# A change to a kernel

A Trainium2 kernel in raw Bass. Each change is traced through the code before it is run; then its result is given, and at the end why.

## The inputs

From the reference program:

~~~python
D_MODEL = 1024
BATCH = 1
SEQ = 256
DEPTH = 1
HG_HEADS = 4
HG_DK = 128
HG_DV = 128
HG_KEY_WIDTH = HG_HEADS * HG_DK
HG_WIDTH = HG_HEADS * HG_DV
HG_CHUNK = 64
MB_HEADS = 8
MB_DH = 64
MB_WIDTH = MB_HEADS * MB_DH
MB_BLOCK = 256
MB_TOPK = 3
MB_QCHUNK = 16
REL_BUCKETS = 32
REL_MAX_DIST = 128
N_GROUPS = 4
EXPERTS_PER_GROUP = 8
N_EXPERTS = N_GROUPS * EXPERTS_PER_GROUP
TOP_K = 2
EXPERT_HIDDEN = 512
MOE_BLOCK = 128
DN_ALPHA = (2.0 * DEPTH) ** 0.25
DN_BETA = (8.0 * DEPTH) ** -0.25
NORM_EPS = 1e-5
IN_SIZES = (HG_KEY_WIDTH, HG_KEY_WIDTH, HG_WIDTH, HG_WIDTH, MB_WIDTH, MB_WIDTH, MB_WIDTH, D_MODEL, D_MODEL)
IN_COLS = sum(IN_SIZES)
DEPTH_2 = 2
FOX_HEADS = 8
FOX_HEAD_DIM = 64
DIFF_HEADS = 4
DIFF_HEAD_DIM = 64
DIFF_V_DIM = 2 * DIFF_HEAD_DIM
FOX_WIDTH = FOX_HEADS * FOX_HEAD_DIM
DIFF_WIDTH = DIFF_HEADS * DIFF_V_DIM
MIX_WIDTH = FOX_WIDTH + DIFF_WIDTH
D_FF = 2816
Q_BLOCK = 128
ROPE_THETA = 10000.0
FFN_RES_WEIGHT = 0.5
IN_COLS_2 = int(sum(IN_SPLITS))
def setup_inputs(seed=0):
    out = dict(first_inputs(seed))
    for name, value in second_inputs(seed + 1).items():
        if name != "x":
            out[name + "_2"] = value
    return out
def setup_inputs(seed=0):
    import zlib
    import numpy as np
    out = dict(_drawn_inputs(seed))
    spreads = {}
    factors = {'lb_logits': 3.875,
     'hg_norm_g': 2.798,
     'rel_bias': 3.114,
     'b_group': 4.058,
     'b_expert': 4.35,
     'ffn1_norm_2': 4.287,
     'lambda_q1_2': 4.528,
     'diff_subln_2': 17.005,
     'ffn2_norm_2': 5.815,
     'final_norm_2': 7.493,
     'mix_norm_2': 2.973,
     'lambda_q2_2': 3.714,
     'lambda_k2_2': 3.305}
    for name, (base, spread) in spreads.items():
        noise = np.random.default_rng([zlib.crc32(name.encode()), seed]).standard_normal(out[name].shape)
        drawn = base * np.exp(spread * noise) if base else spread * noise
        out[name] = __import__('jax').numpy.asarray(drawn.astype(out[name].dtype))
    for name, factor in factors.items():
        out[name] = (out[name] * factor).astype(out[name].dtype)
    return out
~~~

## The kernel

This version passes the check below. Parts that the changes do not touch are left out, as marked.

~~~python
import math
from contextlib import ExitStack
import numpy as np
import concourse.bass as bass
from concourse import mybir
F32 = mybir.dt.float32
F32R = mybir.dt.float32r
I32 = mybir.dt.int32
ALU = mybir.AluOpType
ACT = mybir.ActivationFunctionType
AX = mybir.AxisListType
P = 128
T = 256
TT = T // P
# ... lines 15 to 25 left out
EXPERTS = GROUPS * PER_GROUP
# ... lines 27 to 71 left out
CONSTS = {"ident": P, "ones": P, "tri": P, "tri_strict": P, "band": SUB * SUB,
# ... lines 73 to 77 left out
LAYER_PARAMS = {"ffn1": 8, "mix": 8, "ffn2": 8, "subln": 1, "lam": 4}
ROWS = {"b_router": ROUTED}
def offsets(widths):
    at, out = 0, {}
    for name, width in widths.items():
        out[name] = (at, width)
        at += width
    return out, at
PAIRS = KB // 2
BLOCK_ORDER = [*range(0, 8), *range(12, 20), *range(8, 12), *range(20, T_BLOCKS)]
V_ORDER = (2, 3, 0, 1)
V_FIRST = 6
FIRST_V_UNIT = 9
def projection_units():
    blocks = [("t", i) for i in range(0, T_BLOCKS, 2)]
    return blocks[:FIRST_V_UNIT] + [("v", i) for i in range(V_SLOTS)] + blocks[FIRST_V_UNIT:]
def kind_count(u, kind):
    return sum(what == kind for what, _ in projection_units()[:u + 1])
def unit_bank(u):
    return u % 4 if u < 8 else u % 2
def slot_of_block(i):
    n = i // 3
    return n if n < V_FIRST else n + V_SLOTS
def quarter_at(n):
    return 4 + n // 4, n % 4
BAND_AT = [quarter_at(n) for n in (4, 5, 9, 10, 13, 15, 16, 18, 19, 24, 25, 28, 31, 32, 35, 36)]
AB_AT, OUT_AT = 16, 64
MOE_RING = (0, 1, 6, 7, 5, 3, 4, 2)
EXPERT_SETS = 3
AREA_FULL = (0, 2, 1, 3)
ROUNDS = EXPERTS // EXPERT_SETS
LAST_EXPERTS = EXPERTS % EXPERT_SETS
FIRST_FULL = [len(range(i, FIRST_SLOTS, FIRST_RAW)) if i < FIRST_RAW else 1 for i in range(len(PLACES))]
LAYER_FULL = [n + (ROUNDS if i < EXPERT_SLOTS else 0) for i, n in enumerate(FIRST_FULL)]
THIRDS = 3
FIRST_UNREAD = 8
THIRD = SLOT // THIRDS
FIRST_SPLIT = FIRST_SLOTS + 2 * (THIRDS - 1)
FIRST_H = KB + PAIRS + 2 + KB
class Chain:
    def __init__(self, eng, sem):
        self.eng, self.sem, self.n = eng, sem, 0
    def __call__(self, instruction):
        instruction.then_inc(self.sem, 1)
        self.n += 1
        self.eng.wait_ge(self.sem, self.n)
    def mark(self, instruction):
        instruction.then_inc(self.sem, 1)
        self.n += 1
    def wait(self):
        self.eng.wait_ge(self.sem, self.n)
    def restart(self):
        if self.n:
            self.eng.wait_ge(self.sem, self.n)
            self.eng.sem_clear(self.sem)
            self.n = 0
def program(nc, x_in, first_w, moe_w, layer_w, consts_in, late_in, iota_in, params_in, rows_in, b_v_in, out):
    ctx = ExitStack()
    with ctx:
        def sb(name, shape, dt=F32):
            return ctx.enter_context(nc.sbuf_tensor(name, shape, dt))
        def overlaid(name, shape, before, parts, after):
            with nc.sbuf_tensor(name, shape, F32) as first:
                pass
            if before:
                sb(f"{name}_before", [P, before])
            later = [sb(part, [P, *s], F32R) for part, s in parts.items()]
            if after:
                sb(f"{name}_after", [P, after])
            return first, *later
        sems = {}
        def S(name):
            if name not in sems:
                sems[name] = ctx.enter_context(nc.semaphore(name))
            return sems[name]
        c_at, c_n = offsets(CONSTS)
        late_at, late_n = offsets(LATE)
        p_at, p_n = offsets(PARAMS)
        l_at, l_n = offsets(LAYER_PARAMS)
        r_at, r_n = offsets(ROWS)
# ... lines 158 to 165 stand in the diff
        h_t = sb("h_t", [P, KB, T])
        sq = sb("sq", [P, KB, T])
        stat = sb("stat", [P, 4, T])
        vtok, hid_vtok = overlaid("vtok", [P, TT, D], 0, {"hid_vtok": (4, 2, T)}, 0)
        probs, hid_probs = overlaid("probs", [P, 4, TT, T], 0, {"hid_probs": (4, 2, T)}, 0)
# ... lines 171 to 181 stand in the diff
        r_tok = sb("r_tok", [P, TT])
        AREA = 13824
        SPLIT = 2 * (KB + 3) * T
        area, hi_front, skip_front, lo_front, hi_back, lo_back, _, h_split, hid_own = overlaid(
            "area", [P, AREA], 0,
            {"hi_front": (4, T), "skip_front": (8, T), "lo_front": (4, T), "hi_back": (4, T), "lo_back": (4, T),
             "skip_back": (AREA - SPLIT - 24 * T,),
             "h_split": (2, KB, T), "hid_own": (3, 2, T)}, 0)
        h_hi, h_lo = h_split[:, 0], h_split[:, 1]
        def carve(sizes, limit=AREA):
            at, got = 0, {}
            for name, shape in sizes.items():
                n = math.prod(shape)
                v = area[:, at:at + n]
                if len(shape) > 1:
                    names = "abcd"[:len(shape)]
                    v = v.rearrange(f"p ({' '.join(names)}) -> p {' '.join(names)}", **dict(zip(names, shape)))
                got[name] = v
                at += n
            assert at <= limit, at
            return got
        one = carve({"q": (4, T), "f": (4, T), "g": (4, T), "k": (4, T), "mq": (4, T), "mk": (4, T),
                     "grow": (4, T), "gates_mid": (4, T), "x_hi_end": (4, T), "bias": (MB_HEADS, LOCAL),
                     "gates": (8, T)})
        q_hg, f_hg, g_hg, k_hg = one["q"], one["f"], one["g"], one["k"]
        mq, mk, grow, bias = one["mq"], one["mk"], one["grow"], one["bias"]
        b_v = one["gates"][:, 0:4, :].rearrange("p a t -> p (a t)")
        band_p = h_t[:, :, :].rearrange("p (r h) t -> p r h t", r=2)
        attended = sq[:, 4:8, :]
        band_rows = stat[:, 0, :]
        hg_scores = h_t[:, 0:6, :].rearrange("p n t -> p (n t)").rearrange("p (h n t) -> p h n t", h=4, n=3)
        wide = h_t[:, :, :].rearrange("p n (d t) -> p n d t", d=SUB)
        bias_row = probs_t[0:8, 0, :, :].rearrange("p a t -> p (a t)")
        AREA_SLOTS = EXPERT_SLOTS * SLOT
        iota, picked = area[:, AREA_SLOTS:AREA_SLOTS + WINDOWS * P], area[:, AREA_SLOTS + WINDOWS * P:AREA_SLOTS + 10 * P]\
            .rearrange("p (s n) -> p s n", s=2)
        after_sums = sq[:, :, :].rearrange("p k t -> p (k t)")
        share, picked_t, y = (after_sums[:, i * T:(i + 1) * T].rearrange("p (s n) -> p s n", s=2) for i in range(3))
        share_t = after_sums[:, 3 * T:4 * T]
        two = {n: after_sums[:, 4 * T + i * P:4 * T + (i + 1) * P] for i, n in enumerate(("sg", "hid", "hid_t"))}
        pick = after_sums[:, 6 * T:6 * T + TT * WIN].rearrange("p (j n) -> p j n", j=TT)
        router_g = probs_t[:, :, :, :].rearrange("p u j t -> p (u j t)")[:, 0:KB * ROUTED]\
            .rearrange("p (k n) -> p k n", k=KB)
        router_parts = probs_t[:, :, :, :].rearrange("p u j t -> p (u j t)")[:, KB * ROUTED:2 * KB * ROUTED]\
            .rearrange("p (k n) -> p k n", k=KB)
        router_b = probs_t[:, :, :, :].rearrange("p u j t -> p (u j t)")[:, 2 * KB * ROUTED:(2 * KB + 1) * ROUTED]
        routing = probs[:, 0:2, :, :].rearrange("p r a t -> p (r a t)")
        counts_t = probs[0:EXPERTS, 2, :, :].rearrange("p a t -> p (a t)")
        three = carve({"qk": (16, T), "od": (4, T), "ncum": (T,), "ffn": (4, T),
                       "late": (late_n,)}, AREA - SPLIT)
        qk, od, ncum = three["qk"], three["od"], three["ncum"]
        partner = h_t
        forget_masks = (h_t[:, 0:6, :].rearrange("p n t -> p (n t)").rearrange("p (h k) -> p h k", k=3 * P),
                        area[:, AREA - 6 * T:AREA].rearrange("p (h k) -> p h k", k=3 * P))
        gate_pair = three["ffn"].rearrange("p (n s) t -> p n s t", n=2)
        pair_t = (probs_t[:, :, :, :].rearrange("p u j t -> p u (j t)"),
                  three["ffn"].rearrange("p (u j) t -> p u (j t)", u=2))
        scratch = nc.dram_tensor("bias_rows_dram", [8, 2 * T], F32, kind="Internal").ap()
        forget_rows = nc.dram_tensor("forget_rows_dram", [8, T], F32, kind="Internal").ap()
        copies = nc.dram_tensor("bias_copies_dram", [P, MB_HEADS * 2 * T], F32, kind="Internal").ap()
        bank = ctx.enter_context(nc.psum_tensor("bank", [P, 8, 512], F32))
        ps = [bank[:, i, :] for i in range(8)]
        ring_full = [S(f"ring_full{i}") for i in range(RING)]
        partner_landed = [S("even_partner_landed"), S("odd_partner_landed")]
        def gate_rows(b):
            return one["gates"][:, b, :] if b < 8 else one["gates_mid"][:, b - 8, :] if b < 12 else f_hg[:, b - 12, :]
        def wide_hi(k):
            return lo_last[:, 0, (8 + k) * T:(9 + k) * T] if k < 4 else h_hi[:, k - 4, :]
        def wide_lo(k):
            return lo_last[:, 0, k * T:(k + 1) * T]
        def ab_hi(k):
            return hi_front[:, k, :] if k < 4 else hi_back[:, k - 4, :]
        def ab_lo(k):
            return lo_front[:, k, :] if k < 4 else lo_back[:, k - 4, :]
        def first_raw(n):
            return ring[:, PLACES[n % FIRST_RAW], :]
        def first_lo(n):
            place = PLACES[n % FIRST_RAW]
            return lo_first[:, place, :] if place < 2 else lo_last[:, place - 5, :]
        def first_hi(n):
# ... lines 262 to 385 left out
        ones, ident = const("ones"), const("ident")
# ... lines 387 to 553 left out
        def _(pe):
# ... lines 555 to 562 left out
            def second_norm_sums():
                keep_clock(7)
                pe.wait_ge(S("folded"), 3)
                for b in range(2):
                    last = pe.matmul(half(0, 0), ones, h_t[:, b, :], start=b == 0, stop=b == 1)
# ... lines 568 to 573 left out
                keep_clock(1)
                for i in range(2):
                    pe.wait_ge(S("folded"), 4 + i)
                    for k in (4 + 2 * i, 5 + 2 * i):
                        for j in range(TT):
                            last = pe.matmul(ps[1][:, j:j + 1], h_t[:, k, j * P:(j + 1) * P], ones[:, 0:1],
# ... lines 580 to 588 left out
                pe.matmul(ps[6][:, 0:1], ones, bias_sum, start=True, stop=True).then_inc(S("sum_ready"), 1)
            def keep_clock(n, bank=3):
                for _ in range(n):
                    pe.matmul(half(bank, 0), ident, consts[:, 0:T], start=True, stop=True)
# ... lines 593 to 670 left out
            def hg_sums():
                pe.wait_ge(S("hg_sq_ready"), 1)
                for n in range(HG_HEADS * TT):
                    last = pe.matmul(ps[3][:, n:n + 1], sq[:, n // 2, n % 2 * P:(n % 2 + 1) * P], ones[:, 0:1],
# ... lines 675 to 786 left out
            unit_read(pe, FIRST_UNITS - 1)
            pe.wait_ge(S("lo_a_ready"), first_split(AB_AT))
            pe.wait_ge(S("h_ready"), KB + PAIRS)
            for j in range(3):
                ab_side(j, 1)
            pe.wait_ge(S("h_ready"), KB + PAIRS + 2)
            for j in range(3):
                ab_side(j, 0).then_inc(S("ab_done"), 1)
            for j in range(3, KB):
                if j % 3 == 0:
                    pe.wait_ge(S("lo_a_ready"), first_split(AB_AT + j // 3))
                if j >= 4:
                    pe.wait_ge(S("mixed_ready"), j - 3)
                ab_side(j, 0)
                ab_side(j, 1).then_inc(S("ab_done"), 1)
            def out_block(j, k):
                i = OUT_AT + j * KB
                n, at = AB_AT + i // PER_SLOT, (i % PER_SLOT + k) * P
                return product(half(4 + j // 2, j % 2), first_hi(n)[:, at:at + P], first_lo(n)[:, at:at + P],
                               wide_hi(k), wide_lo(k), k == 0 and j % 2 == 0, k == KB - 1, skip_group_check=True)
            for k in range(KB - 1):
                pe.wait_ge(S("h_ready"), FIRST_H - KB + k + 1)
                out_block(0, k)
            pe.wait_ge(S("lo_a_ready"), first_split(AB_AT + 3))
            for k in range(KB - 1):
                out_block(1, k)
            pe.wait_ge(S("h_ready"), FIRST_H)
            out_block(0, KB - 1).then_inc(S("slot_used"), 1)
            out_block(1, KB - 1).then_inc(S("wide_done"), 1)
            for j in range(2, KB):
                if j == 4:
                    pe.wait_ge(S("lo_a_ready"), first_split(AB_AT + 4))
                elif j == 7:
                    pe.wait_ge(S("lo_a_ready"), first_split(AB_AT + 5))
                for k in range(KB):
                    last = out_block(j, k)
                if j % 2:
                    last.then_inc(S("wide_done"), 1)
                elif j == 6:
                    last.then_inc(S("slot_used"), 1)
            pe.wait_ge(S("x_by_pool"), 1)
            pe.matmul(half(0, 0), ones, h_t[:, 0, :], start=True, stop=False)
            pe.wait_ge(S("x_updates"), PAIRS - 1)
            pe.matmul(ps[3][:, 400:400 + ROUTED], ones, router_b, start=True, stop=False)
            pe.matmul(ps[3][:, 400:400 + ROUTED], ones[0:1, :], row("b_router", 0, ROUTED), start=False, stop=True)\
                .then_inc(S("logits_done"), 1)
            pe.wait_ge(S("x_updates"), PAIRS)
            pe.matmul(half(0, 0), ones, x_t[:, KB - 2, :], start=False, stop=False)
            pe.matmul(half(0, 0), ones, x_t[:, KB - 1, :], start=False, stop=True).then_inc(S("sum_ready"), 1)
            keep_clock(2, 1)
            def logits_of(p):
                pe.wait_ge(S("centred"), p + 1)
                for k in (2 * p, 2 * p + 1):
                    for j in range(TT):
                        m = pe.matmul(ps[2][:, j * ROUTED:(j + 1) * ROUTED], x_t[:, k, j * P:(j + 1) * P],
                                      router_g[:, k, :], start=k == j == 0, stop=k == KB - 1, skip_group_check=True)
                return m
            def squares_summed(i):
                pe.wait_ge(S("folded"), i + 1)
                for k in (4 * i, 4 * i + 1):
                    for j in range(TT):
                        m = pe.matmul(ps[1][:, j:j + 1], sq[:, k, j * P:(j + 1) * P], ones[:, 0:1],
                                      start=k == j == 0, stop=k == 5, skip_group_check=True)
                return m
            logits_of(0)
            logits_of(1)
            keep_clock(1, 1)
            squares_summed(0)
            logits_of(2)
            squares_summed(1).then_inc(S("sum_ready"), 1)
            logits_of(3).then_inc(S("logits_done"), 1)
            pe.wait_ge(S("router_in"), 4)
            pe.wait_ge(S("scaled"), 4)
            spread_factor(1, 1)
            for j in range(TT):
                for k in range(KB):
                    last = pe.transpose(ps[4 + 2 * j + k // 4][:, k % 4 * P:(k % 4 + 1) * P],
                                        h_t[:, k, j * P:(j + 1) * P], ident)
            last.then_inc(S("x_tok_done"), 1)
            keep_clock(3, 0)
# ... lines 867 to 879 stand in the diff
                      start=True, stop=True)
            pe.matmul(ps[2][:, 192:192 + EXPERTS], counts_t[:, P:2 * P], few, start=True, stop=True)\
                .then_inc(S("starts_done"), 1)
            x_tok = vtok
            def combine(start, told=None):
                for side in range(2):
                    for g in range(GROUP):
                        rows_of = slice(WIN * g, WIN * (g + 1))
                        m = pe.matmul(half(4 + g, side), y[rows_of, side, :], share_t[rows_of, :],
                                      start=start and side == 0, stop=True, skip_group_check=True)
                        if told and side:
                            m.then_inc(S(told), 1)
            def expert_weights(n0, at, turn):
                m = n0 + at // SLOT
                if at % SLOT < D:
                    pe.wait_ge(moe_full[m], moe_fills(m) + 16 + 16 * turn)
                    settled(pe)
                return moe_slot(m)[:, at % SLOT:at % SLOT + D]
            pe.wait_ge(S("x_tok_ready"), 1)
            pe.wait_ge(S("combine_zero"), 1)
            combine(True)
            keep_clock(3, 0)
            pe.wait_ge(S("meta_ready"), 1)
            def expert(turn, held):
                packed = pe.value_load(meta[0:1, bass.ds(EXPERT_SETS * turn + held, 1)], min_val=1,
                                       max_val=16 * (EXPERTS + ASSIGNED // WIN) + WINDOWS)
                before, passes = packed // 16, packed % 16
                n0 = EXPERT_SLOTS * held
                with pe.Fori(0, passes) as w:
                    pe.wait_ge(S("share_t_ready"), before + w + 1)
                    pe.wait_ge(S("select_ready"), before + w + 1)
                    settled(pe)
                    for j in range(TT):
                        for g in range(GROUP):
                            m = pe.matmul(ps[2][WIN * g:WIN * (g + 1), 0:T], pick[:, j, :],
                                          x_tok[:, j, T * g:T * (g + 1)], start=j == 0, stop=j == TT - 1)
                    m.then_inc(S("picked_done"), 1)
                    pe.wait_ge(S("picked_ready"), before + w + 1)
                    settled(pe)
                    for side in range(2):
                        m = pe.transpose(ps[1][:, P * (1 + side):P * (2 + side)], picked[:, side, :], ident)
                    m.then_inc(S("picked_turned"), 1)
                    pe.wait_ge(S("picked_t_ready"), before + w + 1)
                    settled(pe)
                    for k in range(KB):
                        weights = expert_weights(n0, k * D, turn)
                        tokens = picked_t[:, k % 2, k // 2 * WIN:(k // 2 + 1) * WIN]
                        for g in range(GROUP):
                            m = pe.matmul(ps[0][WIN * g:WIN * (g + 1), 0:T], tokens, weights[:, T * g:T * (g + 1)],
                                          start=k == 0, stop=k == KB - 1)
                        if k == 2:
                            m.then_inc(S("expert_slot0_used"), 1)
                        elif k == 5:
                            m.then_inc(S("expert_slot1_used"), 1)
                    m.then_inc(S("up_done"), 1)
                    pe.wait_ge(S("y_ready"), before + w + 1)
                    settled(pe)
                    combine(False)
                    for j in range(TT):
                        m = pe.transpose(ps[2][:, T + j * P:T + (j + 1) * P], share[:, j, :], ident)
                    m.then_inc(S("share_turned"), 1)
                    pe.wait_ge(S("hid_ready"), before + w + 1)
                    settled(pe)
                    pe.transpose(ps[1][:, 0:P], two["hid"], ident).then_inc(S("hid_turned"), 1)
                    pe.wait_ge(S("hid_t_ready"), before + w + 1)
                    settled(pe)
                    for k in range(4):
                        weights = expert_weights(n0, (KB + k) * D, turn)
                        tokens = two["hid_t"][:, k * WIN:(k + 1) * WIN]
                        for g in range(GROUP):
                            m = pe.matmul(ps[3][WIN * g:WIN * (g + 1), 0:T], tokens, weights[:, T * g:T * (g + 1)],
                                          start=k == 0, stop=k == 3)
                        if k == 0:
                            m.then_inc(S("expert_slot2_used"), 1)
                    m.then_inc(S("down_done"), 1)
            with pe.Fori(0, ROUNDS) as turn:
                for held in range(EXPERT_SETS):
                    expert(turn, held)
            for held in range(LAST_EXPERTS):
                expert(ROUNDS, held)
# ... lines 960 to 962 left out
            def norm_sum(value):
                pe.wait_ge(S("sq_summed"), value - 1)
                pe.matmul(half(norm_bank(value), 0), ones, sq[:, 0, :], start=True, stop=True).then_inc(S("sum_ready"), 1)
# ... lines 966 to 970 left out
            def last_sums(p):
                pe.wait_ge(S("sq_ready"), PAIRS * (1 + 3 * LAYERS) + p + 1)
                for k in (2 * p, 2 * p + 1):
                    if k == KB - 1:
                        pe.wait_ge(S("sq_ready"), PAIRS * (2 + 3 * LAYERS) + 1)
                    for j in range(TT):
                        m = pe.matmul(ps[0][:, j:j + 1], sq[:, k, j * P:(j + 1) * P], ones[:, 0:1],
# ... lines 978 to 1035 left out
            def mixer(layer):
# ... lines 1037 to 1069 left out
                def factor_per_token():
                    pe.wait_ge(S("r_ready"), layer + 1)
                    for j in range(TT):
                        m = pe.matmul(ps[5][:, j:j + 1], stat[0:1, 3, j * P:(j + 1) * P], ones[0:1, 0:1],
                                      start=True, stop=True)
                    m.then_inc(S("r_turned"), 1)
                def lam_sum():
                    pe.wait_ge(S("lam_ready"), layer + 1)
                    pe.wait_ge(S("r_tok_ready"), layer + 1)
                    pe.matmul(ps[5][:, 256:258], ones[0:DH, :], lams[0:DH, 0:2], start=True, stop=True)\
                        .then_inc(S("lam_done"), 1)
                def cumulated():
# ... lines 1082 to 1085 left out
                    pe.matmul(ps[5][0:8, P:T], ffs[:, 5, 0, :], ones, start=True, stop=False)
# ... lines 1087 to 1129 left out
                def diff_sum(h):
# ... lines 1131 to 1134 left out
                    m = pe.matmul(half(7, h % 2), ones, sq[:, h, :], start=True, stop=True)
# ... lines 1136 to 1206 left out
        def _(act):
# ... lines 1208 to 1250 left out
            act.activation(lbs[:, 4:12], lbs[:, 4:12], ACT.Exp).then_inc(S("lb_exp"), 1)
# ... lines 1252 to 1272 left out
            def evacuate(u):
# ... lines 1274 to 1279 left out
                for side in range(2):
# ... lines 1281 to 1289 left out
                    elif b < 16:
                        m = act.activation(mq[:, b - 12, :], src, ACT.Identity, bias=lbs[:, 8 + b:9 + b],
# ... lines 1292 to 1374 left out
            act.activation(lbs[:, 1:2], lbs[:, 4:5], ACT.Sqrt)
# ... lines 1376 to 1394 left out
            act.activation(lbs[:, 1:2], lbs[:, 4:5], ACT.Silu)
# ... lines 1396 to 1414 left out
            act.copy(lbs[:, 0:1], lbs[:, 4:5]).then_inc(S("moe_done"), 1)
# ... lines 1416 to 1448 left out
            def norm_root(value, function):
                root("var_ready", 3 + value, stat[:, 0, :], stat[:, 1, :], "std_ready")
                act.activation(lbs[:, 1:2], lbs[:, 4:5], function)
            def table_for_root():
                act.activation(lbs[:, 2:3], lbs[:, 4:5], ACT.Sqrt)
            def swiglu(layer, f):
# ... lines 1455 to 1473 left out
                else:
# ... lines 1475 to 1477 left out
                    act.activation(lbs[:, 1:2], lbs[:, 4:5], ACT.Silu)
# ... lines 1479 to 1515 left out
            def mixer(layer):
# ... lines 1517 to 1562 left out
                act.activation(lams[:, 2:4], ps[5][:, 256:258], ACT.Exp).then_inc(S("lam_exp"), 1)
# ... lines 1564 to 1586 left out
                act.activation(lbs[:, 3:4], lbs[:, 4:5], ACT.Exp)
# ... lines 1588 to 1628 left out
        def _(dve):
            own = Chain(dve, S("dve_own"))
            tt, ts, stt = dve.tensor_tensor, dve.tensor_scalar, dve.scalar_tensor_tensor
# ... lines 1632 to 1670 left out
            def update(value, p, x_by, by, banks=(4, 5, 6, 7)):
                dve.wait_ge(S("wide_done"), wide_before(value) + p + 1)
                xb, pb = x_t[:, 2 * p:2 * p + 2, :], halves(banks[p])
                if by == 1.0:
                    m = stt(xb, xb, x_by, pb, ALU.mult, ALU.add)
                else:
                    m = stt(xb, pb, by, xb, ALU.mult, ALU.add)
# ... lines 1678 to 1692 left out
            def ffn_update(value, at, p):
# ... lines 1694 to 1696 left out
                own(stt(xb, bank[:, first_bank:first_bank + 2, 0:T], 0.5, xb, ALU.mult, ALU.add))
                stt(xb, bank[:, first_bank:first_bank + 2, T:2 * T], 0.5, xb, ALU.mult, ALU.add)\
                    .then_inc(S("x_updates"), 1)
            def last_update(at, k):
                a_part_used(dve, at + GU_SLOTS + k)
                to = DOWN_BANKS[k // 2] + k % 2
                own(stt(x_t[:, k, :], ps[to][:, 0:T], 0.5, x_t[:, k, :], ALU.mult, ALU.add))
                stt(x_t[:, k, :], ps[to][:, T:2 * T], 0.5, x_t[:, k, :], ALU.mult, ALU.add).then_inc(S("x_updates"), 1)
# ... lines 1705 to 1713 left out
            def tokens_lo(value, k):
                dve.wait_ge(S("h_hi_ready"), FIRST_H + KB * (value - 1) + k + 1)
                if value == 1:
                    stt(h_lo[:, k, :], h_t[:, k, :], first_bias[:, k:k + 1], h_hi[:, k, :].bitcast(F32),
                        ALU.add, ALU.subtract).then_inc(S("h_ready"), 1)
                    return
                stt(h_lo[:, k, :], x_t[:, k, :], norm_gain(value, k), h_hi[:, k, :].bitcast(F32),
# ... lines 1721 to 1750 left out
            def second_norm():
# ... lines 1752 to 1757 left out
                for p in range(PAIRS):
                    pair = x_t[:, 2 * p:2 * p + 2, :]
                    stt(pair, over(ps[0][:, 0:T], 2), -1.0 / D, pair, ALU.mult, ALU.add).then_inc(S("centred"), 1)
# ... lines 1761 to 1771 left out
                for k in range(KB):
                    stt(h_t[:, k, :], x_t[:, k, :], gain_first[:, k:k + 1], ps[1][:, T:2 * T], ALU.mult, ALU.mult)\
# ... lines 1774 to 1780 left out
            def first_factor():
# ... lines 1782 to 1784 left out
                own(stt(stat[:, 1, :], half_of(5), 2.0, stat[:, 1, :], ALU.mult, ALU.add))
# ... lines 1786 to 1799 left out
            own(tt(lbs[:, 0:4], l0, l1, ALU.max))
            tt(lbs[:, 4:8], l0, lbs[:, 0:4], ALU.subtract)
            tt(lbs[:, 8:12], l1, lbs[:, 0:4], ALU.subtract).then_inc(S("lb_shifted"), 1)
# ... lines 1803 to 1810 left out
            own(tt(lbs[:, 0:4], lbs[:, 4:8], lbs[:, 8:12], ALU.add))
            own(dve.reciprocal(lbs[:, 8:12], lbs[:, 0:4]))
            own(tt(lbs[:, 12:16], lbs[:, 4:8], lbs[:, 8:12], ALU.mult))
            own(ts(lbs[:, 16:20], lbs[:, 12:16], -1.0, 1.0, ALU.mult, ALU.add))
            ts(lbs[:, 20:24], param("b_in", 12, 4), DH ** -0.5, None, ALU.mult).then_inc(S("lb_ready"), 1)
# ... lines 1816 to 1823 left out
            for h in range(HG_HEADS):
                ts(f_hg[:, h, :], f_hg[:, h, :], lbs[:, 16 + h:17 + h], lbs[:, 12 + h:13 + h], ALU.mult, ALU.add)
                m = ts(k_hg[:, h, :], k_hg[:, h, :], lbs[:, 16 + h:17 + h], None, ALU.mult)
# ... lines 1827 to 1886 left out
            def hg_gated():
                dve.wait_ge(S("hg_sq_ready"), 1)
                for h in range(HG_HEADS):
                    own.mark(stt(grow[:, h, :], ps[4 + h // 2][:, h % 2 * T:(h % 2 + 1) * T], param("hg_g", h),
# ... lines 1891 to 1988 left out
            mix(4)
            mixed_wide_lo(3)
            mix(5)
            mixed_wide_lo(4)
            mix(6)
            mixed_wide_lo(5)
            mixed_wide_lo(6)
            mix(7)
            mixed_wide_lo(7)
            split_lo(20)
            split_lo(21)
            raw_router = first_raw(FIRST_SLOTS - 1)[:, ROUTER_AT:ROUTER_AT + KB * ROUTED]
            own(tt(router_parts, raw_router.rearrange("p (k n) -> p k n", k=KB),
                   over(params[:, p_at["ln1_b"][0]:p_at["ln1_b"][0] + KB], ROUTED, 2), ALU.mult))
            own.mark(dve.tensor_reduce(router_b, router_parts.rearrange("p k n -> p n k"), AX.X, ALU.add))
            own.mark(tt(router_g, raw_router.rearrange("p (k n) -> p k n", k=KB),
                        over(params[:, p_at["ln1_g"][0]:p_at["ln1_g"][0] + KB], ROUTED, 2), ALU.mult))
            residual(1, ALPHA, 1.0)
            dve.wait_ge(S("sum_ready"), 1)
            for p in range(PAIRS):
                pair = x_t[:, 2 * p:2 * p + 2, :]
                stt(pair, over(ps[0][:, 0:T], 2), -1.0 / D, pair, ALU.mult, ALU.add).then_inc(S("centred"), 1)
            for i in range(2):
                dve.wait_ge(S("sq_ready"), 2 * i + 2)
                a, b = sq[:, 4 * i:4 * i + 2, :], sq[:, 4 * i + 2:4 * i + 4, :]
                tt(a, a, b, ALU.add).then_inc(S("folded"), 1)
            router_bias = routing[:, 964:964 + ROUTED]
            dve.wait_ge(S("logits_done"), 1)
            own.mark(dve.tensor_copy(router_bias, ps[3][:, 400:400 + ROUTED]))
            for k in range(4, KB):
                ts(h_t[:, k, :], x_t[:, k, :], param("ln1_g", k), None, ALU.mult).then_inc(S("scaled"), 1)
            dve.wait_ge(S("sum_ready"), 2)
            ts(r_tok[:], ps[1][:, 0:TT], 1.0 / D, EPS, ALU.mult, ALU.add).then_inc(S("var_ready"), 1)
            dve.wait_ge(S("std_ready"), 2)
            dve.reciprocal(r_tok[:], r_tok[:]).then_inc(S("factor_ready"), 1)
            def table(at, n):
                return routing[:, at:at + TT * n].rearrange("p (j n) -> p j n", j=TT)
            logits, e1, e2 = table(64, ROUTED), table(192, EXPERTS), table(256, EXPERTS)
            masked, keyed, rank_of = table(320, EXPERTS), table(384, EXPERTS), table(448, EXPERTS)
            shares = table(832, EXPERTS)
            chosen, keyed_g, shifted = table(512, GROUPS), table(544, GROUPS), table(896, GROUPS)
            penalty = table(576, GROUPS)
            gmax, rank, gsum, pgrp = (routing[:, a:a + TT] for a in (608, 610, 612, 614))
            top1, top2, den, w1, w2 = (routing[:, a:a + TT] for a in (616, 618, 620, 622, 624))
            second = routing[:, 960:960 + TT]
            assigned = table(0, EXPERTS)
            def first_of(values, best, rev, key, where):
                own(tt(key, values, over(best, values.shape[2], 2), ALU.is_equal))
                own(tt(key, key, over(rev, TT), ALU.mult))
                own(dve.tensor_reduce(rank, key, AX.X, ALU.max))
                own(tt(where, key, over(rank, values.shape[2], 2), ALU.is_equal))
            dve.wait_ge(S("logits_done"), 2)
            dve.wait_ge(S("factor_ready"), 2)
            for j in range(TT):
                own.mark(stt(logits[:, j, :], ps[2][:, j * ROUTED:(j + 1) * ROUTED], r_tok[:, j:j + 1], router_bias,
                             ALU.mult, ALU.add))
            own.wait()
            lg = logits[:, :, 0:GROUPS]
            own(dve.tensor_reduce(gmax, lg, AX.X, ALU.max))
            tt(shifted, lg, over(gmax, GROUPS, 2), ALU.subtract).then_inc(S("group_shifted"), 1)
            first_of(lg, gmax, const("rev_group"), keyed_g, chosen)
            own(ts(penalty, chosen, -2.0 * NEG, NEG, ALU.mult, ALU.add))
            le = logits[:, :, GROUPS:].rearrange("p j (g e) -> p j g e", g=GROUPS)
            me = masked.rearrange("p j (g e) -> p j g e", g=GROUPS)
            own(tt(me, le, over(penalty, PER_GROUP, 3), ALU.min))
            own(dve.tensor_reduce(top1, masked, AX.X, ALU.max))
            first_of(masked, top1, const("rev_expert"), keyed, e1)
            own(stt(masked, e1, 3.0 * NEG, masked, ALU.mult, ALU.add))
            own(dve.tensor_reduce(top2, masked, AX.X, ALU.max))
            tt(second, top2, top1, ALU.subtract).then_inc(S("second_shifted"), 1)
            first_of(masked, top2, const("rev_expert"), keyed, e2)
            tt(assigned, e1, e2, ALU.add).then_inc(S("assigned_ready"), 1)
            dve.wait_ge(S("group_exp"), 1)
            own(dve.tensor_reduce(gsum, shifted, AX.X, ALU.add))
            own(dve.reciprocal(pgrp, gsum))
            dve.wait_ge(S("second_exp"), 1)
            own(ts(den, second, 1.0, None, ALU.add))
            own(dve.reciprocal(den, den))
            own(tt(w1, pgrp, den, ALU.mult))
            own(tt(w2, w1, second, ALU.mult))
            dve.wait_ge(S("counts_done"), 1)
            cnt, passes = counts_t[:, 0:P], counts_t[:, P:2 * P]
            more = counts_t[:, 2 * P:2 * P + WINDOWS - 1]
            own(dve.tensor_copy(cnt, ps[3][0:EXPERTS, P:2 * P]))
# ... lines 2073 to 2080 stand in the diff
            dve.wait_ge(S("starts_done"), 1)
            own(dve.tensor_copy(routing[0:1, 704:704 + 2 * EXPERTS], ps[2][0:1, 160:160 + 2 * EXPERTS]))
            passes_f, before_f = (routing[0:1, 704 + i * EXPERTS:704 + (i + 1) * EXPERTS] for i in range(2))
            packed_f = routing[0:1, 768:768 + EXPERTS]
            own.mark(stt(packed_f, before_f, 16.0, passes_f, ALU.mult, ALU.add))
# ... lines 2086 to 2091 stand in the diff
                packed = dve.value_load(meta[0:1, bass.ds(e, 1)], min_val=1,
                                        max_val=16 * (EXPERTS + ASSIGNED // WIN) + WINDOWS)
                before, passes_r = packed // 16, packed % 16
                with dve.Fori(0, passes_r) as w:
                    first = nc.s_assert_within(w * P, 0, (WINDOWS - 1) * P,
                                               skip_runtime_bounds_check_because="an expert has at most T tokens")
                    for j in range(TT):
                        place = rank_of[:, j, bass.ds(e, 1)]
                        m = ts(pick[:, j, :], iota[:, bass.ds(first, WIN)], place, None,
                               ALU.is_equal)
                    m.then_inc(S("select_ready"), 1)
                    for j in range(TT):
                        place = rank_of[:, j, bass.ds(e, 1)]
                        ts(share[:, j, :], iota[:, bass.ds(first, P)], place,
                           shares[:, j, bass.ds(e, 1)], ALU.is_equal, ALU.mult)
                    dve.wait_ge(S("picked_turned"), before + w + 1)
                    settled(dve)
                    by_block = params[:, p_at["ln1_b"][0]:p_at["ln1_b"][0] + KB].rearrange("p (g s) -> p s g", s=2)
                    tt(picked_t.rearrange("p s (g n) -> p s g n", n=WIN),
                       ps[1][:, P:3 * P].rearrange("p (s g n) -> p s g n", s=2, n=WIN), over(by_block, WIN, 3), ALU.add)\
                        .then_inc(S("picked_t_ready"), 1)
                    dve.wait_ge(S("moe_silu"), before + w + 1)
                    settled(dve)
                    tt(two["hid"], two["sg"], ps[0][:, P:2 * P], ALU.mult).then_inc(S("hid_ready"), 1)
                    dve.wait_ge(S("hid_turned"), before + w + 1)
                    settled(dve)
                    dve.tensor_copy(two["hid_t"], ps[1][:, 0:P]).then_inc(S("hid_t_ready"), 1)
            dve.wait_ge(S("x_by_pool"), 2)
            residual(2, ALPHA, 1.0)
            second_norm()
            def layer_constants(layer):
                for i in range(2):
                    m = tt(lams[0:DH, i:i + 1], gain(layer, "lam", 2 * i)[0:DH], gain(layer, "lam", 2 * i + 1)[0:DH],
                           ALU.mult)
                m.then_inc(S("lam_ready"), 1)
                tt(lams[:, 5:6], gain(layer, "subln", 0), lam_init(layer, 1), ALU.mult)
            def swiglu(layer, f):
                at = LAYER_SLOTS * layer + FFN2_AT * f
                value = 3 * layer + 1 + 2 * f
                if at:
                    squares_summed(value)
                    if f:
                        lo_b(at + 1)
                    own(rms_factor(value))
                else:
                    first_factor()
                for c in range(CHUNKS):
                    n = CHUNKS * (2 * layer + f) + c
                    first_bank = (GATE_BANKS if at else FIRST_GATE_BANKS)[c % 4]
                    dve.wait_ge(S("halves_copied"), n + 1)
                    both, sg, hid = gate_pair[:, n % 2], gate_pair[:, n % 2, 0, :], gate_pair[:, n % 2, 1, :]
                    tt(both, bank[:, first_bank:first_bank + 2, 0:T], both, ALU.add).then_inc(S("halves_summed"), 1)
                    dve.wait_ge(S("halves_summed"), n + 1)
                    tt(sg, sg, stat[:, 3, :], ALU.mult).then_inc(S("gate_scaled"), 1)
                    if f == 0 and c == 4:
                        layer_constants(layer)
                    if c + 3 < CHUNKS:
                        lo_parts(at, c + 3)
                    elif c != CHUNKS - 2:
                        lo_a(at + GU_SLOTS + (0, 0, 1)[c + 3 - CHUNKS])
                    dve.wait_ge(S("silu_done"), n + 1)
                    dve.wait_ge(S("up_scaled"), n + 1)
                    own(tt(hid, sg, hid, ALU.mult))
                    hid_hi, hid_lo = hid_split(c)[:, 0, :], hid_split(c)[:, 1, :]
                    own(dve.tensor_copy(hid_hi, hid))
                    tt(hid_lo, hid, hid_hi.bitcast(F32), ALU.subtract).then_inc(S("hid_made"), 1)
                for j in range(KB):
                    p = j // 2
                    if not at and j == 1:
                        dve.wait_ge(S("x_updates"), 3 * PAIRS)
                    if value == 3 * LAYERS and p == PAIRS - 1:
                        last_update(at, j)
                    elif j % 2:
                        ffn_update(value + 2, at, p)
                    if j < KB - 2:
                        lo_a(at + GU_SLOTS + 2 + j)
                    if not at and j == 0:
                        for pair in range(PAIRS):
                            residual_scaled(pair)
                    if j == KB - 2:
# ... lines 2172 to 2178 left out
            def mixer(layer):
# ... lines 2180 to 2219 left out
                def reciprocals(n):
# ... lines 2221 to 2223 left out
                    if n < 4:
                        own(m)
                        r = small[:, first + 1, 3, :]
                        m = ts(r, r, lams[:, 4:5], None, ALU.mult)
# ... lines 2228 to 2240 left out
                def diff_norm(i):
                    pair = slice(2 * i, 2 * i + 2)
                    stt(h_t[:, pair, :], od[:, pair, :], lams[:, 5:6], h_t[:, pair, :], ALU.mult, ALU.mult)\
# ... lines 2244 to 2262 left out
                for j in range(TT):
                    m = stt(ffs[:, 0, j, :], ps[FORGET_BANKS[j]][:, VCOLS:VCOLS + 8], r_tok[:, j:j + 1],
# ... lines 2265 to 2267 left out
                stt(ffs[:, 1, :, :], z, -1.0, z, ALU.mult, ALU.min).then_inc(S("forget_shifted"), 1)
# ... lines 2269 to 2274 left out
                stt(ffs[:, 5, :, :], z, 0.0, ffs[:, 4, :, :], ALU.min, ALU.subtract).then_inc(S("log_f_ready"), 1)
                dve.wait_ge(S("lam_exp"), layer + 1)
                own(stt(lams[:, 4:5], lams[:, 3:4], lam_init(layer, 0), lams[:, 2:3], ALU.subtract, ALU.subtract))
# ... lines 2278 to 2344 left out
            for k in range(KB):
                stt(h_t[:, k, :], x_t[:, k, :], param("final", k), ps[0][:, T:2 * T], ALU.mult, ALU.mult)\
                    .then_inc(S("h_made"), 1)
def constant_tables():
# ... lines 2349 to 2360 left out
    tables = {
        "ident": np.eye(P), "ones": np.ones((P, P)), "tri": idx[:, None] <= idx[None, :],
# ... lines 2363 to 2478 left out
~~~

## The check

Each version is built for the chip and then run in the instruction-level simulator with its race detector on. The run must end, and the outputs must be finite and agree with the reference within bounds. A version can fail by a data race, a semaphore race, a deadlock, NaN or inf, wrong values, a read of memory that it has not written, or a refusal by the build. The simulator fills memory that was never written with NaN and refuses most reads of bytes that still belong to an earlier tile.

## Change 1, to the kernel above

~~~diff
--- before.py
+++ after.py
@@ -158,8 +158,6 @@
         consts = sb("consts", [P, c_n])
         params = sb("params", [P, p_n])
         rows = sb("rows", [1, r_n])
-        lbs = sb("lbs", [P, 24])
-        lams = sb("lams", [P, 8])
         ring, lo_first, w_hi, lo_last = overlaid("ring", [P, RING, SLOT], 0, {
             "lo_first": (2, SLOT), "w_hi": (HI_BUFS, SLOT), "lo_last": (3, SLOT)}, 0)
         x_t = sb("x_t", [P, KB, T])
@@ -171,11 +169,13 @@
         probs_t, hid_probs_t = overlaid("probs_t", [P, 2, TT, T], 0, {"hid_probs_t": (2, 2, T)}, 0)
         small = sb("small", [P, 4, 4, TT])
         meta = sb("meta", [1, 2 * EXPERTS], I32)
+        lbs = sb("lbs", [P, 24])
         negb_tile = sb("negb", [P, 12])
         negb = negb_tile[:, 0:4]
         norm_cols = sb("norm_cols", [P, 4 * KB + 2])
         gain_squared, gain_bias, gain_first, bias_squared = (norm_cols[:, KB * i:KB * (i + 1)] for i in range(4))
         bias_sum, bias_mean = norm_cols[:, 4 * KB:4 * KB + 1], norm_cols[:, 4 * KB + 1:4 * KB + 2]
+        lams = sb("lams", [P, 8])
         ffs = sb("ffs", [P, 6, TT, 8])
         band = sb("band", [P, 8, SUB])
         decays = sb("decays", [P, 2, 4 * NSUB])
@@ -867,13 +867,13 @@
             pe.wait_ge(S("assigned_ready"), 1)
             assigned = routing[:, 0:TT * EXPERTS].rearrange("p (j e) -> p j e", j=TT)
             strict = const("tri_strict")
-            pe.matmul(ps[3][:, 0:EXPERTS], strict, assigned[:, 0, :], start=True, stop=True)
-            pe.matmul(ps[3][:, EXPERTS:2 * EXPERTS], ones, assigned[:, 0, :], start=True, stop=False)
-            pe.matmul(ps[3][:, EXPERTS:2 * EXPERTS], strict, assigned[:, 1, :], start=False, stop=True)
             pe.matmul(ps[3][0:EXPERTS, P:2 * P], assigned[:, 0, :], ones, start=True, stop=False)
             pe.matmul(ps[3][0:EXPERTS, P:2 * P], assigned[:, 1, :], ones, start=False, stop=True)\
                 .then_inc(S("counts_done"), 1)
-            keep_clock(1, 0)
+            pe.matmul(ps[3][:, 0:EXPERTS], strict, assigned[:, 0, :], start=True, stop=True)
+            pe.matmul(ps[3][:, EXPERTS:2 * EXPERTS], ones, assigned[:, 0, :], start=True, stop=False)
+            pe.matmul(ps[3][:, EXPERTS:2 * EXPERTS], strict, assigned[:, 1, :], start=False, stop=True)\
+                .then_inc(S("ranks_done"), 1)
             pe.wait_ge(S("counts_ready"), 1)
             few = strict[0:EXPERTS, 0:EXPERTS]
             pe.matmul(ps[2][:, 160:160 + EXPERTS], counts_t[:, P:2 * P], ident[0:EXPERTS, 0:EXPERTS],
@@ -2073,8 +2073,6 @@
             own(ts(more, const("full", EXPERTS), cnt[:, 0:1], None, ALU.is_lt))
             own(dve.tensor_reduce(cnt[:, 1:2], more, AX.X, ALU.add))
             ts(passes, const("ones", EXPERTS), cnt[:, 1:2], None, ALU.add).then_inc(S("counts_ready"), 1)
-            own(stt(rank_of, ps[3][:, 0:TT * EXPERTS].rearrange("p (j n) -> p j n", j=TT), 1.0, assigned,
-                    ALU.add, ALU.mult))
             own(tt(shares, e1, over(w1, EXPERTS, 2), ALU.mult))
             own(tt(keyed, e2, over(w2, EXPERTS, 2), ALU.mult))
             own(tt(shares, shares, keyed, ALU.add))
@@ -2086,6 +2084,9 @@
             own.wait()
             dve.tensor_copy(meta[0:1, EXPERTS:2 * EXPERTS], before_f)
             dve.tensor_copy(meta[0:1, 0:EXPERTS], packed_f).then_inc(S("meta_ready"), 1)
+            dve.wait_ge(S("ranks_done"), 1)
+            own(stt(rank_of, ps[3][:, 0:TT * EXPERTS].rearrange("p (j n) -> p j n", j=TT), 1.0, assigned,
+                    ALU.add, ALU.mult))
             dve.wait_ge(S("iota_loaded"), 16)
             dve.wait_ge(S("meta_ready"), 1)
             with dve.Fori(0, EXPERTS) as e:
~~~

### Trace

1. The diff, in order.
   - `lbs` ([P, 24]) and `lams` ([P, 8]) leave the place after `rows`. `lbs` now follows `meta`, and `lams` follows `norm_cols`. Shapes are unchanged.
   - On PE, the two counts matmuls into `ps[3][0:EXPERTS, P:2 * P]` with `counts_done` move ahead of the three rank matmuls into `ps[3][:, 0:64]`. The last rank matmul increments a new `ranks_done`. `keep_clock(1, 0)` (bank 0) is removed.
   - On DVE, the `rank_of` stt, which reads `ps[3][:, 0:64]`, leaves the place after `counts_ready`.
   - It reappears after the `meta_ready` increment, behind `dve.wait_ge(S("ranks_done"), 1)`.

2. The moved tiles. Is either name used before its new line, or does the total grow? The printed lines between the old and new places name neither tile. Both are allocated once with the same 96 and 32 bytes per partition, so the total holds. Overlaid regions such as `ring` carve only their own span. Four-byte columns stay aligned to their element. This hunk closes.

3. The new PE order, with EXPERTS = 4 * 8 = 32. `assigned_ready` reaches 1. Counts matmul 1 has `start=True` on partitions 0 to 31, columns 128 to 255 of bank 3, and counts matmul 2 accumulates and signals `counts_done`. Then come rank matmul A on columns 0 to 31 and rank matmuls B and C on columns 32 to 63, over all 128 partitions. C signals `ranks_done`. Only after C does PE wait on `counts_ready`.

4. Do the later `start=True` flags spoil the counts? The Trainium skill's PSUM page says that a first matmul clears written-bits over the bank and the touched quadrants, but not the data. The counts group has ended by then, so its data survives. B starts after A has ended, and only C adds to B. Accumulation closes.

5. DVE at `counts_done` = 1 runs `own(dve.tensor_copy(cnt, ps[3][0:EXPERTS, P:2 * P]))`. This reads bank 3, partitions 0 to 31, columns 128 to 255. What orders it against A, B and C? PE has no wait between counts matmul 2 and A: the next PE wait is `counts_ready`, after C. DVE waits only for `counts_done`, which says nothing about C; its `ranks_done` wait comes far later. So the copy and A, B, C are unordered.

6. Do they conflict? The columns are disjoint, 128 to 255 against 0 to 63, so no byte is shared. The bank is the same, however, and A, B and C write partitions 0 to 127, which contain quadrant 0, the one that DVE reads. The Trainium skill's PSUM page states that a TensorE write and a VectorE read in one bank and quadrant at once collide even at disjoint columns, that the hardware does not arbitrate, and that guarding goes by bank and quadrant. The stored order put all bank-3 writes before `counts_done`, and only a bank-0 matmul and a wait came after it. The reordering opens exactly this pair.

7. Could timing keep them apart? PE issues A immediately behind counts matmul 2, while DVE reacts to the increment that matmul 2 posts. Three matmuls are then pending, so overlap is likely, and no semaphore excludes it in any case.

8. The moved `rank_of` read. It waits for `ranks_done`, which follows C; A and B complete before C because matmuls complete in program order. `rank_of` occupies routing columns 448 to 511. The instructions now ahead of it use 704 to 831 for meta and 832 to 895 for `shares`, with `keyed` at 384 to 447, so nothing overlaps. `own(...)` waits for its result before the `Fori` reads `rank_of`.

9. Could PE overwrite bank 3 before that read? The expert loop's down matmuls write `ps[3]`, but each pass first waits for `select_ready`, which DVE increments after `rank_of` is done. The printed PE lines after `starts_done` use banks 0, 2 and 4 upward until then. This closes.

10. Is there a deadlock? PE reaches `ranks_done` with no wait on DVE beyond `assigned_ready`; `counts_ready` is produced before DVE waits for `ranks_done`; `starts_done` follows `counts_ready`. No cycle forms. `ranks_done` has one increment and one wait, both printed.

11. Weighing: the moved tiles, the accumulation bits and the late `rank_of` all close. The remaining fault is the bank-3, quadrant-0 pair of step 5, which no semaphore orders and which is met at the first counts copy. The forecast is a PSUM bank conflict between the rank matmuls and the DVE counts copy.

Verdict before the run: it fails with a data race (chance of passing: 8 in 100).

### Result

The version failed with a data race.

~~~text
PsumBankConflict: PSUM bank conflict (core 0): DVE READ(bank) and the earlier PE WRITE(bank) both use PSUM bank 3, partitions 0-31, and nothing orders them: the earlier instruction is PE instruction #1681 and engine DVE is only synchronized with PE instructions through #1678.
Prior Instruction I-2797 :  PE Matmult out=[dt.float32@bank_set+1568:[[4096, 128], [1, 32]]] in=[dt.float32@probs_set+32:[[2048, 128], [1, 32]], dt.float32@consts_set+384:[[1142, 128], [1, 128]]] start_tensor_calc=False stop_tensor_calc=True tile_size=(128, 128) tile_position=(0, 0)  update:S[ranks_done]++1
Current Instruction I-12115 : DVE TensorCopy wait:S[counts_done]>=1 out=[dt.float32@probs_set+1024:[[2048, 32], [1, 128]]] in=[dt.float32@bank_set+1664:[[4096, 32], [1, 128]]]  update:S[dve_own]++1
~~~

## Trying a fix

Steps 5 and 6 found this: the DVE TensorCopy waiting on counts_done (through PE #1678) meets PE #1681, the matmul signalling ranks_done, in bank 3, partitions 0-31. The counts need another bank; bank 2 is free after assigned_ready and rewritten only after counts_ready.

~~~diff
--- before.py
+++ after.py
@@ -868,6 +868,6 @@
             assigned = routing[:, 0:TT * EXPERTS].rearrange("p (j e) -> p j e", j=TT)
             strict = const("tri_strict")
-            pe.matmul(ps[3][0:EXPERTS, P:2 * P], assigned[:, 0, :], ones, start=True, stop=False)
-            pe.matmul(ps[3][0:EXPERTS, P:2 * P], assigned[:, 1, :], ones, start=False, stop=True)\
+            pe.matmul(ps[2][0:EXPERTS, P:2 * P], assigned[:, 0, :], ones, start=True, stop=False)
+            pe.matmul(ps[2][0:EXPERTS, P:2 * P], assigned[:, 1, :], ones, start=False, stop=True)\
                 .then_inc(S("counts_done"), 1)
             pe.matmul(ps[3][:, 0:EXPERTS], strict, assigned[:, 0, :], start=True, stop=True)
@@ -2070,5 +2070,5 @@
             cnt, passes = counts_t[:, 0:P], counts_t[:, P:2 * P]
             more = counts_t[:, 2 * P:2 * P + WINDOWS - 1]
-            own(dve.tensor_copy(cnt, ps[3][0:EXPERTS, P:2 * P]))
+            own(dve.tensor_copy(cnt, ps[2][0:EXPERTS, P:2 * P]))
             own(ts(more, const("full", EXPERTS), cnt[:, 0:1], None, ALU.is_lt))
             own(dve.tensor_reduce(cnt[:, 1:2], more, AX.X, ALU.add))
~~~

DVE copies the counts from bank 2 while the rank matmuls write bank 3. DVE has read the logits in bank 2 before assigned_ready, and the start matmuls reuse that bank only after counts_ready, which follows the copy. No semaphore count or space total changes. The remaining risk is a left-out reader of bank 2 or a second fault in the late rank_of, both unlikely. Chance of passing: 90 in 100.

The patched version passed the check.

The run confirms that counts in bank 2 and ranks in bank 3 satisfy the race detector and the output bounds; the patched version was not run on a chip. The patch cures the fault and keeps the counts-first order, the late `rank_of` and the moved tiles. It adds no wait. Neither hunk was tested alone. By the printed lines, a DVE wait for `ranks_done` ahead of the counts copy would also order the pair; it was not tried. That bank 2 has no further reader rests partly on left-out lines.

## Why change 1 failed

The deciding rule, in the Trainium skill's PSUM page, is bank by quadrant. The page measures `PSUM_COLLISION` and wrong read data even at disjoint columns, so a run on a chip can end with that error and wrong counts if the two overlap in time; this kernel was not run on one.

Before the change the rank matmuls stood ahead of `counts_done`, so the copy's wait covered them too, and `keep_clock(1, 0)` behind it used bank 0.

The trace in hindsight. The forecast was right, and steps 5 and 6 decided it.

Step 8 is false in "use 704 to 831 for meta": `packed_f` starts at 768 and holds 32, so those columns end at 799. Step 9 is false in "use banks 0, 2 and 4 upward until then": the expert's first bank-2 write, into `ps[2]`, follows its `select_ready` wait. Neither changes the finding.

Step 7's "overlap is likely" is a guess about timing; the message shows only missing order. Step 9 also rests on `half`, whose lines are left out. The patched version keeps the moved tiles and the late `rank_of`, which settles those doubts for the simulator.

To carry over. When matmuls are reordered around a semaphore increment, list every PE write now behind that increment that no wait holds back until the read is done, and compare its PSUM bank and quadrants, not its columns, with what the waiting engine reads.
